# A change to a kernel

A Trainium2 kernel in raw Bass for eight cores. Each change is traced through the code before it is run; then its result is given, and at the end why.

## The inputs

From the reference program:

~~~python
D_MODEL = 1024
BATCH = 16
SEQ = 2048
DEPTH = 2
CHUNK = 64
Q_BLOCK = 128
N_MIXERS = 2
N_RET_LAYERS = (DEPTH + 1) // 2
N_MLA_LAYERS = DEPTH // 2
RMS_EPS = 1e-6
ROPE_THETA = 10000.0
RET_HEADS = D_MODEL // 256
RET_QK_DIM = 256
RET_V_DIM = 2 * D_MODEL // RET_HEADS
RET_GAMMA_BASE = -5.0
MLA_HEADS = D_MODEL // 128
MLA_Q_RANK = 384
MLA_KV_RANK = D_MODEL // 4
MLA_NOPE_DIM = 128
MLA_ROPE_DIM = 64
MLA_V_DIM = 128
MLA_QK_DIM = MLA_NOPE_DIM + MLA_ROPE_DIM
MASK_VALUE = -1e30
FFN_DIM = 2816
CONV_WIDTH = 3
kernel_name = "hybrid_retention_mla_convffn_trunk"
def setup_inputs(seed: int = 0) -> dict:
    key = jax.random.key(seed)
    ks = jax.random.split(key, 20)
    def dense(k, lead, fan_in, fan_out):
        return jax.random.normal(k, (lead, fan_in, fan_out), jnp.float32) * (fan_in ** -0.5)
    def gain(k, shape):
        return 1.0 + 0.01 * jax.random.normal(k, shape, jnp.float32)
    R, M, L = N_RET_LAYERS, N_MLA_LAYERS, DEPTH
    ret_in_width = 2 * RET_HEADS * RET_QK_DIM + 2 * RET_HEADS * RET_V_DIM
    mla_in_width = MLA_Q_RANK + MLA_KV_RANK + MLA_ROPE_DIM
    return {
        "x": jax.random.normal(ks[0], (BATCH, SEQ, D_MODEL), jnp.float32),
        "ret_norm": gain(ks[1], (R, D_MODEL)),
        "ret_w_in": dense(ks[2], R, D_MODEL, ret_in_width),
        "ret_gn": gain(ks[3], (R, RET_HEADS, RET_V_DIM)),
        "ret_w_out": dense(ks[4], R, RET_HEADS * RET_V_DIM, D_MODEL),
        "mla_norm": gain(ks[5], (M, D_MODEL)),
        "mla_w_in": dense(ks[6], M, D_MODEL, mla_in_width),
        "mla_q_norm": gain(ks[7], (M, MLA_Q_RANK)),
        "mla_w_qb": dense(ks[8], M, MLA_Q_RANK, MLA_HEADS * MLA_QK_DIM),
        "mla_kv_norm": gain(ks[9], (M, MLA_KV_RANK)),
        "mla_w_kvb": dense(ks[10], M, MLA_KV_RANK, MLA_HEADS * (MLA_NOPE_DIM + MLA_V_DIM)),
        "mla_q_head_norm": gain(ks[11], (M, MLA_QK_DIM)),
        "mla_k_head_norm": gain(ks[12], (M, MLA_QK_DIM)),
        "mla_w_out": dense(ks[13], M, MLA_HEADS * MLA_V_DIM, D_MODEL),
        "ffn_norm": gain(ks[14], (L, D_MODEL)),
        "ffn_w_in": dense(ks[15], L, D_MODEL, 2 * FFN_DIM),
        "ffn_conv_w": jax.random.normal(ks[16], (L, CONV_WIDTH, FFN_DIM), jnp.float32) * (CONV_WIDTH ** -0.5),
        "ffn_conv_b": 0.01 * jax.random.normal(ks[17], (L, FFN_DIM), jnp.float32),
        "ffn_w_out": dense(ks[18], L, FFN_DIM, D_MODEL),
    }
~~~

## The kernel

This version passes the check below. Parts that the changes do not touch are left out, as marked.

~~~python
import numpy as np
from contextlib import ExitStack
import concourse.bass as bass
import concourse.mybir as mybir
from concourse.bass_utils import run_bass_kernel_spmd
F32 = mybir.dt.float32
BF16 = mybir.dt.bfloat16
AF = mybir.ActivationFunctionType
ALU = mybir.AluOpType
D = 1024
S = 2048
NC8 = 8
# ... lines 13 to 41 left out
    for G in range(2):
# ... lines 43 to 54 left out
def pack_weights(inp):
# ... lines 56 to 82 left out
    for G in range(2):
# ... lines 84 to 92 left out
    for name, (kc, cols) in weight_shapes().items():
        assert w[name].shape == (128, kc, cols), name
        parts.append(np.ascontiguousarray(w[name], dtype=np.float32).reshape(-1))
# ... lines 96 to 99 left out
def pack_params(inp):
# ... lines 101 to 108 left out
    for half in range(2):
        p[64 * half:64 * half + 64, P_QHR] = inp['mla_q_head_norm'][0][128:192]
        p[64 * half:64 * half + 64, P_KHR] = inp['mla_k_head_norm'][0][128:192]
# ... lines 112 to 117 left out
def const_tables():
# ... lines 119 to 124 left out
    mrope = np.stack([np.cos(ang), np.sin(ang)], axis=1).astype(np.float32)
    lg = np.log1p(-2.0 ** (-5.0 - np.arange(4, dtype=np.float64)))
    tok = (np.arange(16)[None, :] * 128 + np.arange(128)[:, None] - 1024).astype(np.float64)
    gtab = np.zeros((128, 2, 16, 4), np.float64)
    gtab[:, 0] = np.exp(-lg[None, None, :] * tok[:, :, None])
    gtab[:, 1] = np.exp(lg[None, None, :] * tok[:, :, None]) * 256.0 ** -0.5
    j = np.arange(128)[:, None]
    i = np.arange(128)[None, :]
    rmask = np.zeros((128, 4, 128), np.float64)
    for h in range(4):
        rmask[:, h] = np.where(j <= i, 1.0, np.where(j // 64 == i // 64, np.exp(lg[h] * 2.0 * (j - i)), 0.0))
    misc = np.zeros((128, 384), np.float32)
    misc[:, 0:128] = np.eye(128, dtype=np.float32)
    misc[:, 128:256] = np.where(j // 64 <= i // 64, 0.0, -30000.0)
    for half in range(2):
        for i in range(32):
            misc[64 * half + 32 + i, 256 + 64 * half + i] = -1.0
            misc[64 * half + i, 256 + 64 * half + 32 + i] = 1.0
    return rrope, mrope, gtab.astype(np.float32), rmask.astype(np.float32), misc
class Sig:
    def __init__(self, nc, es, name, table):
        self.handle = es.enter_context(nc.semaphore(name))
        self.count = 0
        self.known = table
        self.seen_now = {}
    def up(self, event, by=1):
        self.count += by
        self.seen_now[event] = self.count
        return self.handle, by
    def also(self, event):
        self.seen_now[event] = self.count
    def at(self, event):
        if self.known is None:
            return self.handle, 0
        return self.handle, self.known[event]
class Queue:
    def __init__(self, engine):
        self.engine = engine
        self.passed = {}
    def wait_ge(self, handle, value):
        if self.passed.get(handle.name, 0) < value:
            self.passed[handle.name] = value
            self.engine.wait_ge(handle, value)
SIGNALS = ('const', 'pe_norm', 'pe_ssq', 'pe_g', 'pe_a', 'pe_y',
           'act_sq', 'act_ln', 'act_rstd', 'act_base', 'act_silu',
           'dve_h', 'dve_tap', 'dve_halo', 'dve_u', 'dve_x', 'dve_sqs',
           'pe_rq', 'pe_rk', 'pe_rv', 'pe_rg', 'pe_rs', 'pe_ro', 'pe_rst',
# ... lines 172 to 182 stand in the diff
    order = []
    for s in range(2):
        L = s * 4
        for h in range(4):
            last = 4 * h + 3
            order.append(('rq%d' % h, ('pe_rq', (L, last))))
            order.append(('rk%d' % h, ('pe_rk', (L, last))))
            order.append(('rv%da' % h, ('pe_rv', (L, last, 3))))
            order.append(('rv%db' % h, ('pe_rv', (L, last, 3))))
            order.append(('rg%da' % h, ('pe_rg', (L, last, 3))))
            order.append(('rg%db' % h, ('pe_rg', (L, last, 3))))
            order.append(('ro%da' % h, ('pe_y', (L, last, 3))))
            order.append(('ro%db' % h, ('pe_y', (L, last, 7))))
        order += ffn_order(L + 1, 0)
        L = s * 4 + 2
        for i in range(3):
            order.append(('mi%d' % i, ('pe_in', (L, 3, 2 * i + 1))))
        order.append(('mq00', ('pe_q', (L, 6, 2))))
        order.append(('mkv0', ('pe_v', (L, 0, 15))))
        order.append(('mq01', ('pe_q', (L, 7, 2))))
        order.append(('mo00', ('pe_y', (L, 0, 3, 7))))
        order.append(('mo01', ('pe_y', (L, 0, 3, 7))))
        order.append(('mq10', ('pe_q', (L, 14, 2))))
        order.append(('mq11', ('pe_q', (L, 15, 2))))
        order.append(('mkv1', ('pe_v', (L, 1, 15))))
        order.append(('mo10', ('pe_y', (L, 1, 3, 7))))
        order.append(('mo11', ('pe_y', (L, 1, 3, 7))))
        order += ffn_order(L + 1, 1)
    return order
def ffn_order(L, l):
    order = []
    for T in range(2):
        for f in range(NF):
            order.append(('f%di%d' % (l, f), ('pe_a', (L, T, f))))
        for d in range(8):
            order.append(('f%do%d_0' % (l, d), ('pe_y', (L, T, d, 1))))
            order.append(('f%do%d_1' % (l, d), ('pe_y', (L, T, d, 1))))
    return order
def emit(tables):
    nc = bass.Bass("TRN2", target_bir_lowering=False)
    widx, wtot = weight_index()
    xin = nc.dram_tensor("xin", [2, 128, 8, S], F32, kind="ExternalInput").ap()
    wts = nc.dram_tensor("wts", [wtot], F32, kind="ExternalInput").ap()
    prm_d = nc.dram_tensor("prm", [128, NPRM], F32, kind="ExternalInput").ap()
    rrope_d = nc.dram_tensor("rrope", [128, 2, S], F32, kind="ExternalInput").ap()
    mrope_d = nc.dram_tensor("mrope", [128, 2, S], F32, kind="ExternalInput").ap()
    gtab_d = nc.dram_tensor("gtab", [128, 2, 16, 4], F32, kind="ExternalInput").ap()
# ... lines 230 to 233 left out
    sig = {}
    for name in (SIGNALS + DMA_SIGNALS + tuple('ring%d' % i for i in range(RING))
                 + tuple('%s%d%d' % (way, ti, q) for way in ('xi', 'xo') for ti in range(4) for q in range(4))):
        sig[name] = Sig(nc, es, 's_' + name, None if tables is None else tables[name])
# ... lines 238 to 252 left out
    identb = place("identb", [128, 128], BF16)
    negmb = place("negmb", [128, 128], BF16)
# ... lines 255 to 302 left out
    m_P = place("m_P", [128, 3, 512], BF16)
# ... lines 304 to 327 left out
    psum = es.enter_context(nc.psum_tensor("psum", [128, 8, 512], F32))
    te, ve, ac, po, sy = nc.tensor, nc.vector, nc.scalar, nc.gpsimd, nc.sync
    pe, dve, act, pool, sp = Queue(te), Queue(ve), Queue(ac), Queue(po), Queue(sy)
# ... lines 331 to 333 left out
    pe_pos = {}
# ... lines 335 to 341 left out
    def pe_up(name, event):
        pe_pos[(name, event)] = len(pe_pos)
        return sig[name].up(event)
# ... lines 345 to 369 left out
    def act_squares(L, ti, cs=range(8)):
        if (L, ti) in norm_before:
# ... lines 372 to 376 left out
    def pe_norm(L, ti, bank, squared='act_sq'):
# ... lines 378 to 380 left out
        if added_up(L, ti):
            pe.wait_ge(*sig['dve_sqs'].at((L, ti)))
            mm = te.matmul(psum[:, bank, :], ones[:], sqs[:, ti % 2, :], start=True, stop=True)
        else:
            for c in range(8):
                pe.wait_ge(*sig[squared].at((L, ti, c)))
                mm = te.matmul(psum[:, bank, :], ones[:], sq8[:, c, :], start=c == 0, stop=c == 7)
        mm.then_inc(*pe_up('pe_norm', (L, ti)))
# ... lines 389 to 391 left out
        before = norm_before[(L, ti)]
# ... lines 393 to 406 left out
    def dve_norm(L, ti, cs=range(8)):
# ... lines 408 to 416 left out
    def pe_ffn(L, l):
        for T in range(2):
            for f in range(NF):
                w = weight('f%di%d' % (l, f))
                g0 = 4 * ((T * NF + f) % 2)
                for tt in range(2):
                    take(g0 + tt)
                    for c in range(8):
                        pe.wait_ge(*sig['dve_h'].at((L, T * 2 + tt, c)))
                        mm = te.matmul(psum[:, g0 + tt, :], w[:, c, 128:256], hT[:, T * 2 + tt, c, :],
                                       start=c == 0, stop=c == 7)
                    free[g0 + tt] = sig['dve_tap'].at((L, T, f, 'last'))
                mm.then_inc(*pe_up('pe_g', (L, T, f)))
                for tt in range(2):
                    take(g0 + 2 + tt)
                    for c in range(8):
                        mm = te.matmul(psum[:, g0 + 2 + tt, :], w[:, c, 0:128], hT[:, T * 2 + tt, c, :],
                                       start=c == 0, stop=c == 7)
                    free[g0 + 2 + tt] = sig['dve_u'].at((L, T, f))
                mm.then_inc(*pe_up('pe_a', (L, T, f)))
# ... lines 437 to 439 left out
            for i in range(16):
# ... lines 441 to 447 left out
                for kk in range(NF):
                    pe.wait_ge(*sig['dve_u'].at((L, T, kk)))
                    mm = te.matmul(psum[:, b, :], wo[kk // 11][:, kk % 11, :], f_u[:, kk, tt * 512:(tt + 1) * 512],
                                   start=kk == 0, stop=kk == NF - 1)
                mm.then_inc(*pe_up('pe_y', (L, T, d, tt)))
# ... lines 453 to 550 left out
    def pe_ret_ssq(L, ti, bank):
# ... lines 552 to 554 left out
        for b in range(4):
            for c in range(8):
                pe.wait_ge(*sig['act_sq'].at((L, ti, c)))
                mm = te.matmul(psum[:, bank, b:b + 1], sq8[:, c, b * 128:(b + 1) * 128], ones[:, 0:1],
                               start=c == 0, stop=c == 7)
        mm.then_inc(*pe_up('pe_ssq', (L, ti)))
# ... lines 561 to 570 left out
    def pe_ret_qk(L, m, which, half):
        h, it = m // 4, m % 4
        name = ('pe_rq', 'pe_rk')[which]
        if it == 0 and half == 0:
            ret_w[which] = weight(('rq%d', 'rk%d')[which] % h)
        b = ret_take((L, m, 'qk', which, half))
        assert b == 4 + 2 * which + half
        for c in range(8):
            pe.wait_ge(*sig['dve_h'].at((L, it, c)))
            mm = te.matmul(psum[:, b, :], ret_w[which][:, c, half * 128:(half + 1) * 128], hT[:, it, c, :],
                           start=c == 0, stop=c == 7)
        if half == 1:
            mm.then_inc(*pe_up(name, (L, m)))
        free[b] = sig['dve_rt'].at((L, m, which))
    def pe_ret_vg(L, m, which, blk):
        h, it = m // 4, m % 4
# ... lines 587 to 590 left out
        for c in range(8):
            mm = te.matmul(psum[:, b, :], hT[:, it, c, blk * 128:(blk + 1) * 128],
                           ret_w[(which, 'ab'[c // 4])][:, c % 4, :], start=c == 0, stop=c == 7)
        mm.then_inc(*pe_up(('pe_rv', 'pe_rg')[which], (L, m, blk)))
        free[b] = sig[('act_rv', 'act_rg')[which]].at((L, m, blk))
    def pe_ret_s(L, a):
# ... lines 597 to 599 left out
        for c in range(4):
            cols = slice(c * 128, (c + 1) * 128)
            for half in range(2):
                mm = te.matmul(psum[:, 3, cols], r_k[:, a % 2, half, cols], r_q[:, a % 2, half, cols],
                               start=half == 0, stop=half == 1)
        mm.then_inc(*pe_up('pe_rs', (L, a)))
# ... lines 606 to 608 left out
    def pe_ret_out(L, a, c):
        first = a % 4 == 0 and c == 0
# ... lines 611 to 613 left out
        if not first:
            old = 4 * a + c - 1
            pe.wait_ge(*sig['act_rst'].at((L, old)))
            for half in range(2):
                te.matmul(psum[:, b, :], r_q[:, a % 2, half, cols], r_st[:, old % 2, half, :],
                          start=half == 0, stop=False)
        pe.wait_ge(*sig['dve_rp'].at((L, a)))
        pe.wait_ge(*sig['act_rv'].at((L, a, c)))
        te.matmul(psum[:, b, :], r_P[:, c, :], r_v[:, a % 2, c, :], start=first, stop=True
                  ).then_inc(*pe_up('pe_ro', (L, a, c)))
# ... lines 624 to 627 left out
        if first:
            take(0)
            take(1)
        for half in range(2):
            mm = te.matmul(psum[:, half, :], r_kt[:, a % 2, c, half * 128:(half + 1) * 128], r_v[:, a % 2, c, :],
                           start=first, stop=True, skip_group_check=True)
        mm.then_inc(*pe_up('pe_rst', (L, 4 * a + c)))
        free[0] = free[1] = sig['act_rst'].at((L, 4 * a + c))
    def pe_ret_y(L, y, d):
# ... lines 637 to 641 left out
        for vc in range(4):
            pe.wait_ge(*sig['act_rut'].at((L, y, vc)))
            mm = te.matmul(psum[:, b, :], w[:, vc, (d % 4) * 128:(d % 4 + 1) * 128], r_uT[:, y % 2, vc, :],
                           start=vc == 0, stop=vc == 3)
        mm.then_inc(*pe_up('pe_y', (L, y, d)))
# ... lines 647 to 701 left out
        h, it = m // 4, m % 4
# ... lines 703 to 711 left out
        it = m % 4
# ... lines 713 to 798 left out
        it = y % 4
# ... lines 800 to 833 left out
    def pool_ret_r(L, ti):
        blk = slice(4 * ti, 4 * ti + 4)
        loads_until(pe_pos[('pe_ssq', (L, ti))])
# ... lines 837 to 839 left out
        po.tensor_tensor(out=r_r[:, blk], in0=r_ms[:, blk], in1=r_half[:], op=ALU.pow
                         ).then_inc(*sig['pool_r'].up((L, ti, 'r')))
        pool.wait_ge(*sig['pool_r'].at((L, ti, 'r')))
        po.tensor_tensor(out=r_r2[:, blk], in0=r_r[:, blk], in1=r_r[:, blk], op=ALU.mult
                         ).then_inc(*sig['pool_r'].up((L, ti, 'r2')))
        po.tensor_tensor(out=r_sc[:, blk, :], in0=gtab[:, 1, blk, :],
# ... lines 846 to 848 left out
        po.tensor_tensor(out=r_vs[:, blk, :], in0=gtab[:, 0, blk, :],
                         in1=r_r2[:, blk].unsqueeze(2).broadcast_to([128, 4, 4]), op=ALU.mult
                         ).then_inc(*sig['pool_r'].up((L, ti)))
    def pool_ret_rs(L, a, c):
        k = a % 2
        blk = (a % 4) * 4 + c
        loads_until(pe_pos[('pe_ro', (L, a, c))])
# ... lines 856 to 858 left out
        po.tensor_scalar(out=r_rs[:, 0, k, c:c + 1], in0=r_ss[:, k, c:c + 1], scalar1=1.0 / 512, scalar2=EPS,
                         op0=ALU.mult, op1=ALU.add).then_inc(*sig['pool_rs'].up((L, a, c, 'ms')))
        pool.wait_ge(*sig['pool_rs'].at((L, a, c, 'ms')))
        po.tensor_tensor(out=r_rs[:, 1, k, c:c + 1], in0=r_rs[:, 0, k, c:c + 1], in1=r_half[:, 0:1], op=ALU.pow
                         ).then_inc(*sig['pool_rs'].up((L, a, c, 'pow')))
        pool.wait_ge(*sig['pool_rs'].at((L, a, c, 'pow')))
        po.tensor_tensor(out=r_rs[:, 2, k, c:c + 1], in0=r_rs[:, 1, k, c:c + 1], in1=r_sc[:, blk, a // 4:a // 4 + 1],
# ... lines 866 to 883 left out
    def pe_mla_isum(L, tt, which, b):
# ... lines 885 to 887 left out
        for k in ks:
            pe.wait_ge(*sig['act_in'].at((L, tt, k)))
            mm = te.matmul(psum[:, b, :], ones[:], m_sqi[:, k, :], start=k == ks[0], stop=k == ks[-1])
        mm.then_inc(*pe_up('pe_isum', (L, tt, which)))
        free[b] = sig['act_iln'].at((L, tt, which))
    def pe_mla_krot(L, tt, b, b2):
# ... lines 894 to 897 left out
        te.matmul(psum[:, b, :], rotb[:], m_xgk[:], start=True, stop=True).then_inc(*pe_up('pe_rot', (L, 'k', tt)))
# ... lines 899 to 901 left out
        for blk in range(4):
            mm = te.matmul(psum[:, b2, blk:blk + 1], m_sqi[:, 5, blk * 128:(blk + 1) * 128], ones[:, 0:1],
                           start=True, stop=True)
        mm.then_inc(*pe_up('pe_kr2', (L, tt)))
        free[b2] = sig['dve_kr2'].at((L, tt))
    def pe_mla_in(L):
        wi = [weight('mi%d' % i) for i in range(3)]
        n = 0
        for tt in range(4):
            for fc in range(6):
# ... lines 912 to 915 left out
                for c in range(8):
                    pe.wait_ge(*sig['dve_h'].at((L, tt, c)))
                    mm = te.matmul(psum[:, b, :], wi[fc // 2][:, c, (fc % 2) * 128:(fc % 2 + 1) * 128], hT[:, tt, c, :],
                                   start=c == 0, stop=c == 7)
                mm.then_inc(*pe_up('pe_in', (L, tt, fc)))
# ... lines 921 to 939 left out
    steps = [(G, it, hl, jb) for G in range(2) for it in range(4) for hl in range(4) for jb in range(4 * it + 4)]
    NS = len(steps)
    step_no = {st: n for n, st in enumerate(steps)}
    def phase_of(n):
        G, it, hl, jb = steps[n]
# ... lines 945 to 952 left out
    def q_pieces(n):
        ph = phase_of(n)
        if ph == 8:
            return []
        i = n - phase_first[ph]
        length = phase_last[ph] - phase_first[ph] + 1
        out = []
        for u, j, eighth in ((ph + 2, 7, 0), (ph + 3, 0, 1), (ph + 3, 1, 2), (ph + 3, 2, 3), (ph + 2, 5, 4), (ph + 3, 3, 5),
                             (ph + 3, 4, 6), (ph + 3, 6, 7)):
            if u < 16 and eighth * length // 8 == i:
                out.append((u, j))
        return out
# ... lines 965 to 968 left out
    def y_pieces(n):
        G, it, hl, jb = steps[n]
        r = n - step_no[(G, it, 0, 0)]
# ... lines 972 to 974 left out
    misc_bank = {}
    mla_w = {}
    def misc(key, bank=None):
        b = bank
        if b is None:
            b = 6 + misc_next[0] % 2
            misc_next[0] += 1
        misc_bank[key] = b
        take(b)
        return b
    def pe_mla_qpart(L, u, part, bank=None):
        G, it, p = unit(u)
        if it == 0 and part == 0:
            mla_w[('q', G, p)] = weight('mq%d%d' % (G, p))
        w = mla_w[('q', G, p)]
        b = misc((L, u, 'q', part), bank)
        c0 = (256, 0, 128)[part]
        for k in range(3):
            pe.wait_ge(*sig['dve_c'].at((L, it, k)))
            mm = te.matmul(psum[:, b, :], w[:, k, c0:c0 + 128], m_cq(it)[:, k, :], start=k == 0, stop=k == 2)
        mm.then_inc(*pe_up('pe_q', (L, u, part)))
        free[b] = sig['dve_qf'].at((L, u, part))
    def pe_mla_qsum(L, u, head, bank=None):
        b = misc((L, u, 'sum', head), bank)
        pe.wait_ge(*sig['act_qsq'].at((L, u, 1 + head)))
        te.matmul(psum[:, b, :], ones[:], m_sqq[:, 1 + head, :], start=True, stop=False)
        te.matmul(psum[:, b, :], half_ones[:, head, :], m_sqq[:, 0, :], start=False, stop=True
                  ).then_inc(*pe_up('pe_qs', (L, u, head)))
        free[b] = sig['act_qln'].at((L, u, head))
    def pe_mla_qrot(L, u):
        b = misc((L, u, 'rot'))
        pe.wait_ge(*sig['dve_xg'].at((L, u, 1)))
        te.matmul(psum[:, b, :], rotb[:], m_xg[:], start=True, stop=True).then_inc(*pe_up('pe_rot', (L, u)))
        free[b] = sig['dve_t'].at((L, u))
    def pe_mla_y(L, G, it, d):
        if it == 0 and d == 0:
            mla_w['o'] = [weight('mo%d%d' % (G, p)) for p in range(2)]
        w = mla_w['o']
        b = misc((L, G, it, 'y', d))
        for hl in range(4):
            pe.wait_ge(*sig['turn_o%d' % (hl % 2)].at((L, G, it, hl)))
            mm = te.matmul(psum[:, b, :], w[hl // 2][:, hl % 2, d * 128:(d + 1) * 128], m_oT[:, hl, :],
                           start=hl == 0, stop=hl == 3)
        mm.then_inc(*pe_up('pe_y', (L, G, it, d)))
        free[b] = sig['dve_x'].at((L, G, it, d))
    def pe_mla_s(L, n):
        G, it, hl, jb = steps[n]
# ... lines 1022 to 1028 stand in the diff
        pe.wait_ge(*sig['dve_qn'].at((L, u, head)))
        pe.wait_ge(*sig['dve_qr'].at((L, u)))
# ... lines 1031 to 1039 stand in the diff
        G, it, hl, jb = steps[n]
# ... lines 1041 to 1057 stand in the diff
    def pe_mla_k(L, G, hl, tt, b):
        pe.wait_ge(*sig['dve_c'].at((L, tt, 4)))
        for c in range(2):
            mm = te.matmul(psum[:, b, :], mla_w['kv'][:, c, hl * 128:(hl + 1) * 128], m_ckv(tt)[:, c, :],
                           start=c == 0, stop=c == 1)
        mm.then_inc(*pe_up('pe_k', (L, G, hl, tt)))
        free[b] = sig['dve_kn'].at((L, G, hl, tt))
    def pe_mla_ksum(L, G, i):
        hl, tt = i // 4, i % 4
        if i == 0:
            take(5)
        pe.wait_ge(*sig['act_ksq'].at((L, G, hl, tt)))
        for blk in range(4):
            col = (tt * 4 + blk) * 4 + hl
            mm = te.matmul(psum[:, 5, col:col + 1], m_P[:, i % 3, blk * 128:(blk + 1) * 128], ones[:, 0:1],
                           start=True, stop=True)
        mm.then_inc(*pe_up('pe_ks', (L, G, hl, tt)))
        free[5] = sig['dve_kt'].at((L, G))
    def pe_mla_v(L, G, tb):
        b = (16 + tb) % 5
        take(b)
        for c in range(2):
            mm = te.matmul(psum[:, b, :], m_ckv(tb // 4)[:, c, (tb % 4) * 128:(tb % 4 + 1) * 128],
                           mla_w['kv'][:, c, 512:1024], start=c == 0, stop=c == 1)
        mm.then_inc(*pe_up('pe_v', (L, G, tb)))
        free[b] = v_done(L, G, tb)
    def kv_pieces(G, i):
        return ({0: [(0, 6), (0, 7)], 3: [(0, 5)], 4: [(1, 0)], 6: [(1, 1)], 8: [(1, 2)], 10: [(1, 3)], 12: [(1, 4)],
                 14: [(1, 6), (1, 7)], 17: [(1, 5)], 19: [(2, 0)], 21: [(2, 1)], 23: [(2, 2)], 26: [(2, 3)], 28: [(2, 4)],
                 31: [(2, 6)]},
                {1: [(10, 7)], 4: [(10, 5)], 17: [(11, 0)], 19: [(11, 1)], 21: [(11, 2)], 24: [(11, 3)], 26: [(11, 4)],
                 30: [(11, 6)]})[G].get(i, [])
    def kv_y(G, i):
        return i - 8 if G == 1 and 8 <= i < 16 else None
    def pe_mla_qpiece(L, u, j):
        if j < 3:
            pe_mla_qpart(L, u, j)
        elif j < 5:
            pe_mla_qsum(L, u, j - 3)
        elif j == 5:
            pe_mla_qrot(L, u)
    def pe_mla_last(L):
        w = mla_w['o']
        ms = {}
        for hls, ds in (((0, 1, 2), range(5)), ((3,), range(5)), ((0, 1, 2, 3), range(5, 8))):
            for d in ds:
                if hls[0] == 0:
                    ms[d] = misc((L, 1, 3, 'y', d), (0, 1, 2, 6, 7, 3, 4, 5)[d])
                for hl in hls:
                    pe.wait_ge(*sig['turn_o%d' % (hl % 2)].at((L, 1, 3, hl)))
                    mm = te.matmul(psum[:, ms[d], :], w[hl // 2][:, hl % 2, d * 128:(d + 1) * 128], m_oT[:, hl, :],
                                   start=hl == 0, stop=hl == 3)
                if hls[-1] == 3:
                    mm.then_inc(*pe_up('pe_y', (L, 1, 3, d)))
                    free[ms[d]] = sig['dve_x'].at((L, 1, 3, d))
    def pe_mla_kv(L, G):
        mla_w['kv'] = weight('mkv%d' % G)
        for i in range(32):
# ... lines 1116 to 1124 left out
            for u, j in kv_pieces(G, i):
                pe_mla_qpiece(L, u, j)
    def pe_mla(L):
        pe_mla_in(L)
        misc_next[0] = 0
        for G in range(2):
            pe_mla_kv(L, G)
            last = step_no[(G, 3, 3, 15)]
            pe_mla_s(L, last - 159)
            pe_mla_s(L, last - 158)
            for n in range(last - 159, last + 1):
# ... lines 1136 to 1138 left out
                for d in y_pieces(n):
                    pe_mla_y(L, *tile_before(*steps[n][:2]), d)
                for u, j in q_pieces(n):
                    pe_mla_qpiece(L, u, j)
                if steps[n] == (1, 3, 1, 8):
                    pe_norm(L + 1, 0, misc((L, 'norm', 0)), 'pool_sq')
                if steps[n] == (1, 3, 3, 4):
                    pe_norm(L + 1, 1, misc((L, 'norm', 1)), 'pool_sq')
        pe_mla_last(L)
    def act_mla_in(L):
        act_squares(L, 2)
        for tt in range(4):
            for fc in range(5):
                act.wait_ge(*sig['pe_in'].at((L, tt, fc)))
                if tt > 0:
                    act.wait_ge(*sig['pe_isum'].at((L, tt - 1, fc // 3)))
# ... lines 1155 to 1158 left out
            act.wait_ge(*sig['pe_in'].at((L, tt, 5)))
            if tt > 0:
                act.wait_ge(*sig['pe_kr2'].at((L, tt - 1)))
# ... lines 1162 to 1177 left out
    def act_mla_irstd(L, tt, which):
        act.wait_ge(*sig['pe_isum'].at((L, tt, which)))
# ... lines 1180 to 1188 left out
    def act_mla_qsq(L, u, part):
        act.wait_ge(*sig['dve_qf'].at((L, u, part)))
        if u > 0:
            act.wait_ge(*sig['pe_qs'].at((L, u - 1, 1 if part != 1 else 0)))
# ... lines 1193 to 1196 left out
    def act_mla_qrstd(L, u, head):
        act.wait_ge(*sig['pe_qs'].at((L, u, head)))
# ... lines 1199 to 1219 left out
    def act_mla_kv(L, G):
        for i in range(32):
            if i < 16:
                hl, tt = i // 4, i % 4
                act.wait_ge(*sig['pe_k'].at((L, G, hl, tt)))
                if i >= 3:
                    act.wait_ge(*sig['pe_ks'].at((L, G, (i - 3) // 4, (i - 3) % 4)))
                elif G == 1:
                    act.wait_ge(*sig['pe_pv'].at((L, step_no[(0, 3, 3, 15)])))
                ac.activation(out=m_P[:, i % 3, :], in_=psum[:, i % 5, :], func=AF.Square
                              ).then_inc(*sig['act_ksq'].up((L, G, hl, tt)))
            elif (i - 16) % 3 != 2:
                tb = i - 16
                act.wait_ge(*sig['pe_v'].at((L, G, tb)))
                if G == 0:
                    act.wait_ge(*sig['dve_one'].at(L))
# ... lines 1236 to 1239 left out
            for u, j in kv_pieces(G, i):
                act_mla_qpiece(L, u, j)
    def act_mla_p(L, n):
        G, it, hl, jb = steps[n]
        n_ = 512 - max(jb * 128 - it * 512, 0)
        act.wait_ge(*sig['pe_s'].at((L, n)))
        act.wait_ge(*sig['dve_kscale'].at((L, G)))
        if n >= 3:
            act.wait_ge(*sig['pe_pv'].at((L, n - 3)))
        ac.activation(out=m_P[:, n % 3, 0:n_], in_=psum[:, n % 3, 0:n_], func=AF.Exp, scale=m_rk[:, jb, hl:hl + 1]
                      ).then_inc(*sig['act_p'].up((L, n)))
    def act_mla(L):
        act_mla_in(L)
        for G in range(2):
            act_mla_kv(L, G)
            last = step_no[(G, 3, 3, 15)]
            act_mla_p(L, last - 159)
            act_mla_p(L, last - 158)
            for n in range(last - 159, last + 1):
                if n + 2 <= last:
                    act_mla_p(L, n + 2)
                for u, j in q_pieces(n):
                    act_mla_qpiece(L, u, j)
                if steps[n] == (1, 3, 1, 10):
                    act.wait_ge(*sig['dve_qn'].at((L, 15, 1)))
                    act_rstd(L + 1, 0)
                if steps[n] == (1, 3, 3, 6):
                    act_rstd(L + 1, 1)
    def dve_mla_in(L):
        dve.wait_ge(*sig['dve_u'].at((L - 1, 1, NF - 1)))
        ve.memset(m_kr[64:128, 0, :], 0.0).then_inc(*sig['dve_one'].up((L, 'a')))
        ve.memset(m_kr[0:64, 1, :], 0.0).then_inc(*sig['dve_one'].up((L, 'b')))
        for tt in range(4):
            for fc in range(5):
# ... lines 1274 to 1277 left out
                if tt == 0 or (tt == 1 and which == 1):
                    dve.wait_ge(*sig['pe_in'].at((L, tt, 5)))
# ... lines 1280 to 1285 left out
            dve.wait_ge(*sig['pe_rot'].at((L, 'k', tt)))
# ... lines 1287 to 1293 left out
            dve.wait_ge(*sig['pe_kr2'].at((L, tt)))
# ... lines 1295 to 1304 left out
        ve.memset(m_v[:, :, :, 128:129], 1.0).then_inc(*sig['dve_one'].up(L))
    def dve_mla_qf(L, u, part):
        dve.wait_ge(*sig['pe_q'].at((L, u, part)))
# ... lines 1308 to 1316 left out
    def dve_mla_xg(L, u, head):
        rows = slice(64 * head, 64 * head + 64)
        dve.wait_ge(*sig['act_qrstd'].at((L, u, head)))
        dve.wait_ge(*sig['dve_qf'].at((L, u, 2)))
        if u > 0:
            dve.wait_ge(*sig['dve_qr'].at((L, u - 1)))
        ve.scalar_tensor_tensor(out=m_xg[rows, :], in0=m_qfr[rows, :], scalar=prm[rows, P_QHR:P_QHR + 1],
                                in1=m_rq[rows, head, :], op0=ALU.mult, op1=ALU.mult
                                ).then_inc(*sig['dve_xg'].up((L, u, head)))
    def dve_mla_qn(L, u, head):
        if u >= 3:
            dve.wait_ge(*sig['pe_s'].at((L, phase_last[u - 3])))
        ve.scalar_tensor_tensor(out=m_qn[:, u % 3, head, :], in0=m_qfn[:, head, :], scalar=prm[:, P_QHN:P_QHN + 1],
                                in1=m_rq[:, head, :], op0=ALU.mult, op1=ALU.mult
                                ).then_inc(*sig['dve_qn'].up((L, u, head)))
    def dve_mla_qrot(L, u):
        G, it, p = unit(u)
        j = 4 + G * 4 + it
        dve.wait_ge(*sig['in_mrope%d' % (j % 2)].at((L, j)))
        dve.wait_ge(*sig['pe_rot'].at((L, u)))
        ve.tensor_tensor(out=m_t[:, 1, :], in0=psum[:, misc_bank[(L, u, 'rot')], :], in1=m_rope[:, j % 2, 1, :],
                         op=ALU.mult).then_inc(*sig['dve_t'].up((L, u)))
        dve.wait_ge(*sig['dve_t'].at((L, u)))
        dve.wait_ge(*sig['pool_t'].at((L, u)))
        if u >= 3:
            dve.wait_ge(*sig['pe_s'].at((L, phase_last[u - 3])))
        ve.tensor_tensor(out=m_qr[:, u % 3, :], in0=m_t[:, 0, :], in1=m_t[:, 1, :], op=ALU.add
                         ).then_inc(*sig['dve_qr'].up((L, u)))
    def dve_mla_qpiece(L, u, j):
        if j < 3:
            dve_mla_qf(L, u, j)
        elif j == 6:
            dve_mla_xg(L, u, 0)
            dve_mla_xg(L, u, 1)
        elif j == 7:
            dve_mla_qn(L, u, 0)
            dve_mla_qn(L, u, 1)
        elif j == 5:
            dve_mla_qrot(L, u)
    def dve_mla_y(L, G, it, d):
        x = xT[:, d, it * 512:(it + 1) * 512]
        dve.wait_ge(*sig['pe_y'].at((L, G, it, d)))
        if G == 1:
            dve.wait_ge(*sig['dve_x'].at((L, 0, it, d)))
        ve.tensor_tensor(out=x, in0=x, in1=psum[:, misc_bank[(L, G, it, 'y', d)], :], op=ALU.add
                         ).then_inc(*sig['dve_x'].up((L, G, it, d)))
        if G == 1:
            sig['dve_x'].also((L, 'tile', it, d))
            if d == 7:
                sig['dve_x'].also((L, 'tile', it))
# ... lines 1367 to 1376 stand in the diff
        if hl >= 2:
            dve.wait_ge(*sig['turn_o%d' % (hl % 2)].at((L, G, it, hl - 2)))
        elif tile_before(G, it):
            dve.wait_ge(*sig['turn_o%d' % (hl % 2)].at((L,) + tile_before(G, it) + (hl + 2,)))
        ve.tensor_tensor(out=m_o[:, hl % 2, 2 * half:2 * half + 2, :], in0=o[:, :, 0:128],
                         in1=m_rec[:, use, :].unsqueeze(2).broadcast_to([128, 2, 128]), op=ALU.mult
                         ).then_inc(*sig['dve_o'].up((L, G, it, hl, half)))
    def dve_mla_kv(L, G):
        before = step_no[(0, 3, 3, 15)]
        for i in range(32):
            tb = i - 16
            if i < 16:
                hl, tt = i // 4, i % 4
                dve.wait_ge(*sig['act_ksq'].at((L, G, hl, tt)))
                if G == 1:
                    dve.wait_ge(*sig['pe_s'].at((L, before)))
                ve.tensor_scalar(out=m_kn[:, hl, tt * 512:(tt + 1) * 512], in0=psum[:, i % 5, :],
                                 scalar1=prm[:, P_KHN:P_KHN + 1], scalar2=None, op0=ALU.mult
                                 ).then_inc(*sig['dve_kn'].up((L, G, hl, tt)))
            elif tb % 3 == 2:
                dve.wait_ge(*sig['pe_v'].at((L, G, tb)))
                ve.tensor_copy(out=m_v[:, tb, :, 0:128], in_=psum[:, (16 + tb) % 5, :].rearrange("p (h d) -> p h d", h=4)
                               ).then_inc(*sig['dve_v'].up((L, G, tb)))
            if i == 18:
                dve.wait_ge(*sig['pe_ks'].at((L, G, 3, 3)))
                if G == 1:
                    dve.wait_ge(*sig['act_p'].at((L, before)))
                ve.tensor_tensor(out=m_rt[:], in0=psum[:, 5, 0:64].rearrange("p (a b) -> p a b", a=16),
                                 in1=m_kr2[:].unsqueeze(2).broadcast_to([128, 16, 4]), op=ALU.add
                                 ).then_inc(*sig['dve_kt'].up((L, G)))
            if i == 24:
                dve.wait_ge(*sig['act_krstd'].at((L, G)))
                ve.tensor_scalar(out=m_rk[:], in0=m_rk[:], scalar1=float(192.0 ** -0.5), scalar2=None, op0=ALU.mult
                                 ).then_inc(*sig['dve_kscale'].up((L, G)))
            if kv_y(G, i) is not None:
                dve_mla_y(L, 0, 3, kv_y(G, i))
            for u, j in kv_pieces(G, i):
                dve_mla_qpiece(L, u, j)
    def dve_mla(L):
        dve_mla_in(L)
        for G in range(2):
            dve_mla_kv(L, G)
            last = step_no[(G, 3, 3, 15)]
            for n in range(last - 159, last + 1):
                G, it, hl, jb = steps[n]
                if jb == 4 * it + 1:
                    dve_mla_o(L, G, it, hl, 0)
                if jb == 4 * it + 3:
                    dve_mla_o(L, G, it, hl, 1)
                for d in y_pieces(n):
                    dve_mla_y(L, *tile_before(G, it), d)
                for u, j in q_pieces(n):
                    dve_mla_qpiece(L, u, j)
                if steps[n] == (1, 3, 1, 13):
                    dve_norm(L + 1, 0, range(0, 4))
                if steps[n] == (1, 3, 2, 1):
                    dve_norm(L + 1, 0, range(4, 8))
                if steps[n] == (1, 3, 3, 9):
                    dve_norm(L + 1, 1, range(0, 4))
                if steps[n] == (1, 3, 3, 12):
# ... lines 1437 to 1442 stand in the diff
        pool.wait_ge(*sig['in_mrope%d' % (j % 2)].at((L, j)))
        pool.wait_ge(*sig['dve_xg'].at((L, u, 1)))
        pool.wait_ge(*sig['dve_qr'].at((L, u - 1)) if u > 0 else sig['dve_kr'].at((L, 3)))
        po.tensor_tensor(out=m_t[:, 0, :], in0=m_xg[:], in1=m_rope[:, j % 2, 0, :], op=ALU.mult
                         ).then_inc(*sig['pool_t'].up((L, u)))
    def pool_squares(L, ti):
        loads_until(pe_pos[('pe_s', (L - 1, step_no[(1, 3, 2 * ti, 0)]))])
        pool.wait_ge(*sig['dve_qn'].at((L - 1, 15, 1)))
        pool.wait_ge(*norm_sum_done(*norm_before[(L, ti)]))
        x_ready(pool, L, ti)
        for c in range(8):
            x = xT[:, c, ti * 512:(ti + 1) * 512]
            po.tensor_tensor(out=sq8[:, c, :], in0=x, in1=x, op=ALU.mult).then_inc(*sig['pool_sq'].up((L, ti, c)))
    def pe_program():
        for s in range(2):
            L = 4 * s
            pe_ret(L)
            pe_ffn(L + 1, 0)
            pe_mla(L + 2)
            pe_ffn(L + 3, 1)
    def act_program():
        act.wait_ge(*sig['in_prm'].at('done'))
        for s in range(2):
            L = 4 * s
            act_ret(L)
            act_ffn(L + 1, 0)
            act_mla(L + 2)
            act_ffn(L + 3, 1)
        for ti in range(4):
            for part in range(4):
                act.wait_ge(*sig['xo%d%d' % (ti, part)].at(1))
    def dve_program():
        ve.memset(ones[:], 1.0).then_inc(*sig['const'].up('ones'))
        ve.memset(half_ones[:], 0.0).then_inc(*sig['const'].up('zero'))
        dve.wait_ge(*sig['const'].at('zero'))
        ve.memset(half_ones[0:64, 0, :], 1.0).then_inc(*sig['const'].up('a'))
        ve.memset(half_ones[64:128, 1, :], 1.0).then_inc(*sig['const'].up('b'))
        ve.memset(r_half[:], -0.5).then_inc(*sig['const'].up('half'))
        dve.wait_ge(*sig['in_prm'].at('done'))
        dve_ret_h(0, 0, range(8))
        for s in range(2):
            L = 4 * s
            dve_ret(L)
            dve_ffn(L + 1, 0)
            dve_mla(L + 2)
            dve_ffn(L + 3, 1)
    def dve_constants():
        dve.wait_ge(*sig['in_misc'].at('done'))
        ve.tensor_copy(out=identb[:], in_=c_misc[:, 0:128]).then_inc(*sig['const'].up('ident'))
        ve.tensor_copy(out=negmb[:], in_=c_misc[:, 128:256]).then_inc(*sig['const'].up('negm'))
        ve.tensor_copy(out=rotb[:], in_=c_misc[:, 256:384]).then_inc(*sig['const'].up('done'))
    next_load = [0]
    def load():
        i = next_load[0]
        name = order[i][0]
        off, (kc, cols) = widx[name]
        n = kc * cols
        po.dma_start(out=ring[:, i % RING, 0:n], in_=wts[off:off + 128 * n].rearrange("(p n) -> p n", p=128),
                     max_dma_last_dim=8192).then_inc(*sig['ring%d' % (i % RING)].up(i, 16))
        next_load[0] += 1
    def loads_until(position):
        while next_load[0] < len(order):
            i = next_load[0]
            if i >= RING:
                which, key = order[i - RING][1]
                if position is not None and pe_pos[(which, key)] > position:
                    return
                pool.wait_ge(*sig[which].at(key))
            load()
    def pool_program():
        load()
        pool.wait_ge(*sig['xi01'].at(0))
        load()
        pool.wait_ge(*sig['xi03'].at(0))
        loads_until(-1)
        pool.wait_ge(*sig['const'].at('half'))
        pool.wait_ge(*sig['in_gtab'].at('done'))
# ... lines 1520 to 1527 stand in the diff
    def sp_rope(L, m):
        it = m % 4
        sy.dma_start(out=r_cs[:, m % 2, :, :], in_=rrope_d[:, :, it * 512:(it + 1) * 512]
                     ).then_inc(*sig['in_rope%d' % (m % 2)].up((L, m), 16))
    def sp_turn_k(L, m):
        if m >= 2:
            sp.wait_ge(*(sig['pe_ro'].at((L, m - 2, 3)) if m % 4 == 1 else sig['pe_rst'].at((L, 4 * m - 5))))
        for half in range(2):
            sp.wait_ge(*sig['dve_rk'].at((L, m) if half else (L, m, 0)))
            sy.dma_start_transpose(out=r_kt[:, m % 2, :, half * 128:(half + 1) * 128], in_=r_k[:, m % 2, half, :]
                                   ).then_inc(*sig['turn_k%d' % (m % 2)].up((L, m), 16))
    def sp_turn_u(L, a):
        if a >= 2:
            sp.wait_ge(*sig['pe_y'].at((L, a - 2, 7)))
        for c in range(4):
            sp.wait_ge(*sig['dve_ru'].at((L, a, c)))
            sy.dma_start_transpose(out=r_uT[:, a % 2, :, c * 128:(c + 1) * 128], in_=r_u[:, c, :]
                                   ).then_inc(*sig['turn_u%d' % (a % 2)].up((L, a), 16))
    def sp_mrope(L, j):
        it = j % 4
        if j >= 6:
            sp.wait_ge(*sig['dve_qr'].at((L, 2 * (j - 6) + 1)))
        elif j >= 2:
            sp.wait_ge(*sig['dve_t'].at((L, 'k', j - 2)))
        sy.dma_start(out=m_rope[:, j % 2, :, :], in_=mrope_d[:, :, it * 512:(it + 1) * 512]
                     ).then_inc(*sig['in_mrope%d' % (j % 2)].up((L, j), 16))
    def sp_turn_o(L, G, it, hl):
        if tile_before(G, it):
            sp.wait_ge(*sig['pe_y'].at((L,) + tile_before(G, it) + (7,)))
        sp.wait_ge(*sig['dve_o'].at((L, G, it, hl, 1)))
        sy.dma_start_transpose(out=m_oT[:, hl, :].rearrange("p (b t) -> p b t", b=4),
                               in_=m_o[:, hl % 2, :, :].rearrange("p b d -> p (b d)")
                               ).then_inc(*sig['turn_o%d' % (hl % 2)].up((L, G, it, hl), 16))
    def sp_x(s, ti, part):
        ts = slice(ti * 512, (ti + 1) * 512)
        sy.dma_start(out=xT[:, 2 * part:2 * part + 2, ts], in_=xin[s][:, 2 * part:2 * part + 2, ts]
                     ).then_inc(*sig['xi%d%d' % (ti, part)].up(s, 16))
    def sp_store(s, ti, part):
        L = 4 * s + 3
        ts = slice(ti * 512, (ti + 1) * 512)
        sp.wait_ge(*sig['dve_x'].at((L, 'tile', ti, 2 * part + 1)))
        sy.dma_start(out=xout[s][:, 2 * part:2 * part + 2, ts], in_=xT[:, 2 * part:2 * part + 2, ts]
                     ).then_inc(*sig['xo%d%d' % (ti, part)].up(s, 16))
    def sp_program():
        sp_x(0, 0, 0)
        sy.dma_start(out=prm[:], in_=prm_d).then_inc(*sig['in_prm'].up('done', 16))
        for part in range(1, 4):
            sp_x(0, 0, part)
        sy.dma_start(out=gtab[:], in_=gtab_d).then_inc(*sig['in_gtab'].up('done', 16))
# ... lines 1577 to 1621 left out
        for ti in range(4):
# ... lines 1623 to 1641 left out
def kernel(**inp):
# ... lines 1643 to 1652 left out
    for c in range(NC8):
        in_maps.append({"xin": xl[c * nseq:(c + 1) * nseq], "wts": wts, "prm": prm, "rrope": rrope,
                        "mrope": mrope, "gtab": gtab, "rmask": rmask, "misc": misc})
    res = run_bass_kernel_spmd(nc, in_maps, core_ids=list(range(NC8)))
# ... lines 1657 to 1659 left out
~~~

## The check

Each version is built for the chip and then run in the instruction-level simulator with its race detector on. The run must end, and the outputs must be finite and agree with the reference within bounds. A version can fail by a data race, a semaphore race, a deadlock, NaN or inf, wrong values, a read of memory that it has not written, or a refusal by the build. The simulator fills memory that was never written with NaN and refuses most reads of bytes that still belong to an earlier tile.

## Change 1, to the kernel above

~~~diff
--- before.py
+++ after.py
@@ -172,11 +172,11 @@
            'act_rv', 'act_rg', 'act_gsq', 'act_rst', 'act_rut',
            'dve_ms', 'dve_rt', 'dve_rq', 'dve_rk', 'dve_rp', 'dve_ru',
            'pool_r', 'pool_rs',
-           'pe_in', 'pe_isum', 'pe_kr2', 'pe_rot', 'pe_k', 'pe_ks', 'pe_v', 'pe_q', 'pe_qs', 'pe_s', 'pe_pv', 'pe_o',
+           'pe_in', 'pe_isum', 'pe_kr2', 'pe_rot', 'pe_k', 'pe_ks', 'pe_v', 'pe_q', 'pe_qs', 'pe_s', 'pe_pv',
            'act_in', 'act_iln', 'act_irstd', 'act_xg', 'act_ksq', 'act_kln', 'act_krstd', 'act_v', 'act_qsq', 'act_qln',
            'act_qrstd', 'act_p',
            'dve_c', 'dve_kr2', 'dve_t', 'dve_kr', 'dve_kn', 'dve_kt', 'dve_kscale', 'dve_v', 'dve_qf', 'dve_qn', 'dve_xg',
-           'dve_qr', 'dve_rec', 'dve_o', 'dve_one', 'pool_sq', 'pool_t')
+           'dve_qr', 'dve_rec', 'dve_o', 'dve_one', 'pool_sq', 'pool_t', 'pool_mask')
 DMA_SIGNALS = ('in_prm', 'in_misc', 'in_gtab', 'in_rmask', 'in_rope0', 'in_rope1', 'in_mrope0', 'in_mrope1',
                'turn_k0', 'turn_k1', 'turn_u0', 'turn_u1', 'turn_o0', 'turn_o1')
 def weight_order():
@@ -1022,7 +1022,6 @@
         u, head = phase_of(n), hl % 2
         b = n % 3
         c0 = max(jb * 128 - it * 512, 0)
-        diag = jb >= 4 * it
         take(b)
         pe.wait_ge(*sig['dve_kn'].at((L, G, hl, jb // 4)))
         pe.wait_ge(*sig['dve_kr'].at((L, jb // 4)))
@@ -1031,9 +1030,7 @@
         te.matmul(psum[:, b, 0:512 - c0], m_kn[:, hl, jb * 128:(jb + 1) * 128], m_qn[:, u % 3, head, c0:512],
                   start=True, stop=False)
         mm = te.matmul(psum[:, b, 0:512 - c0], m_kr[:, head, jb * 128:(jb + 1) * 128], m_qr[:, u % 3, c0:512],
-                       start=False, stop=not diag)
-        if diag:
-            mm = te.matmul(psum[:, b, 0:128], identb[:], negmb[:], start=False, stop=True)
+                       start=False, stop=True)
         mm.then_inc(*pe_up('pe_s', (L, n)))
         free[b] = sig['act_p'].at((L, n))
     def pe_mla_pv(L, n):
@@ -1041,17 +1038,18 @@
         c0 = max(jb * 128 - it * 512, 0)
         pe.wait_ge(*sig['act_p'].at((L, n)))
         pe.wait_ge(*v_done(L, G, jb))
-        for ib in range(c0 // 128, 4):
+        first = c0 // 128
+        for ib in list(range(first + 1, 4)) + [first] if jb > 4 * it and first > 0 else range(first, 4):
             use = ((G * 4 + it) * 4 + hl) * 2 + ib // 2
             b = 3 + use % 3
             o_banks[(L, G, it, hl, ib // 2)] = b
             if jb == 0 and ib % 2 == 0:
                 take(b)
+            if jb >= 4 * it and ib == first:
+                pe.wait_ge(*sig['pool_mask'].at((L, n)))
             mm = te.matmul(psum[:, b, (ib % 2) * 129:(ib % 2) * 129 + 129],
                            m_P[:, n % 3, ib * 128 - c0:ib * 128 - c0 + 128], m_v[:, jb, hl, :],
                            start=jb == 0 and ib % 2 == 0, stop=jb == 4 * it + ib, skip_group_check=True)
-            if jb == 4 * it + ib and ib == 1:
-                mm.then_inc(*pe_up('pe_o', (L, G, it, hl, 0)))
             if ib % 2 == 1:
                 free[b] = sig['dve_o'].at((L, G, it, hl, ib // 2))
         mm.then_inc(*pe_up('pe_pv', (L, n)))
@@ -1367,10 +1365,7 @@
     def dve_mla_o(L, G, it, hl, half):
         o = psum[:, o_banks[(L, G, it, hl, half)], 0:258].rearrange("p (b d) -> p b d", b=2)
         use = (((G * 4 + it) * 4 + hl) * 2 + half) % 3
-        if half == 0:
-            dve.wait_ge(*sig['pe_o'].at((L, G, it, hl, 0)))
-        else:
-            dve.wait_ge(*sig['pe_pv'].at((L, step_no[(G, it, hl, 4 * it + 3)])))
+        dve.wait_ge(*sig['pe_pv'].at((L, step_no[(G, it, hl, 4 * it + 1 + 2 * half)])))
         ve.reciprocal(out=m_rec[:, use, :].unsqueeze(2), in_=o[:, :, 128:129]
                       ).then_inc(*sig['dve_rec'].up((L, G, it, hl, half)))
         dve.wait_ge(*sig['dve_rec'].at((L, G, it, hl, half)))
@@ -1437,6 +1432,30 @@
                     dve_norm(L + 1, 1, range(4, 8))
         for d in range(8):
             dve_mla_y(L, 1, 3, d)
+    def pool_mla(L):
+        units = []
+        for G in range(2):
+            for i in range(32):
+                for u, j in kv_pieces(G, i):
+                    if j == 5:
+                        if G == 1:
+                            pool.wait_ge(*sig['pool_mask'].at((L, step_no[(0, 3, 3, 15)])))
+                        pool_mla_t(L, u)
+                        units.append(u)
+            for n in range(160 * G, 160 * G + 160):
+                g, it, hl, jb = steps[n]
+                if jb >= 4 * it:
+                    loads_until(pe_pos[('pe_s', (L, n))])
+                    pool.wait_ge(*sig['act_p'].at((L, n)))
+                    if units:
+                        pool.wait_ge(*sig['pool_t'].at((L, units[-1])))
+                    po.memset(m_P[64:128, n % 3, 0:64], 0.0).then_inc(*sig['pool_mask'].up((L, n)))
+                masked = [k for k in range(160 * G, n + 1) if steps[k][3] >= 4 * steps[k][1]]
+                for u, j in q_pieces(n):
+                    if j == 5:
+                        pool.wait_ge(*sig['pool_mask'].at((L, masked[-1])))
+                        pool_mla_t(L, u)
+                        units.append(u)
     def pool_mla_t(L, u):
         j = 4 + u // 8 * 4 + u % 8 // 2
         loads_until(pe_pos[('pe_rot', (L, u))])
@@ -1520,8 +1539,7 @@
         for s in range(2):
             L = 4 * s
             pool_ret(L)
-            for u in range(16):
-                pool_mla_t(L + 2, u)
+            pool_mla(L + 2)
             pool_squares(L + 3, 0)
             pool_squares(L + 3, 1)
         loads_until(None)
~~~

### Trace

1. The hunks, in order.
 - Signals: `pe_o` goes, `pool_mask` comes.
 - `pe_mla_s`: the `identb`/`negmb` matmul on PSUM bank n % 3 goes; the `m_kr` matmul now stops the group.
 - `pe_mla_pv`: on diagonal steps the order of `ib` changes, a wait on `pool_mask` precedes block `first`, and the `pe_o` increment goes.
 - `dve_mla_o`: both halves wait `pe_pv` at jb = 4·it + 1 + 2·half.
 - New `pool_mla`: Pool memsets `m_P[64:128, n % 3, 0:64]`, interleaved with `pool_mla_t` and `loads_until`.
 - `pool_program`: the loop over 16 `pool_mla_t` becomes `pool_mla(L + 2)`, still followed by the two `pool_squares` calls.

2. Is the memset the same mask? `misc[:, 128:256] = np.where(j // 64 <= i // 64, 0.0, -30000.0)` is -30000 only for j in 64..127 and i in 0..63. Partitions are keys j, columns are queries i. On diagonal steps c0 = (jb − 4·it)·128, so the diagonal block occupies columns 0..127 of the slot. Writing 0 at partitions 64..127, columns 0..63 gives what exp(-30000 + s) gave. Before the memset the unmasked exp value sits there, and only Pool touches it before the read of block `first`. Values agree. The memset is SBUF only, so Pool may execute it.

3. PSUM groups in `pe_mla_s`. The first matmul has `start=True`, the second now `stop=True`. The Trainium skill's page on PSUM says the last flag has no effect on the bits. The increment of `pe_s` moves to the `m_kr` matmul. This closes.

4. Order in `pe_mla_pv`. For it = 0, jb = 0: `range(0, 4)`, the wait comes at ib = 0 and both banks start at ib 0 and 2. For it = 0, jb = 2: [3, 2], wait before ib = 2. For it = 3, jb = 13: first = 1, order [2, 3, 1]. For jb = 15: [3]. Start flags are set only at jb = 0, where the order is natural, so no bank is started after it was accumulated. The last matmul issued carries `pe_pv`, and matmuls complete in program order on the TensorE page. Blocks above `first` read columns 128 and up, disjoint from the memset.

5. `dve_mla_o` half 0 needs ib 0 and 1 finished: these end at jb = 4·it and 4·it + 1. `step_no[(G, it, hl, 4 * it + 1)]` is that step. Half 1 at 4·it + 3 is unchanged. DVE calls half 0 at `jb == 4 * it + 1`, so the wait fits the place. It closes.

6. Races on `m_P`. Write by ACT: `act_p(n)`. Pool: `pool.wait_ge(*sig['act_p'].at((L, n)))` before the memset. PE waits `pool_mask` for n before block `first`, and its last matmul increments `pe_pv(n)` after that. ACT's next write to the slot waits `pe_pv(n − 3)`. In G = 1, the key squares wait `pe_pv` of step 159. Every pair is ordered.

7. Semaphores and keys. `pool_mask` rises only on Pool, by 1 per memset, and the value awaited is the recorded count. `masked[-1]` is never empty: steps 0 and 160 have it = 0, so jb = 0 is diagonal. `units` goes 0, 1 in the first kv phase, 2 to 9 in phases 0 to 7, 10 in the second kv phase, then 11 to 15, provided phases go by head pairs (the body of `phase_of` is left out). That is the old order.

8. Can Pool stall on a mask while PE needs a weight? `loads_until(pe_pos[('pe_s', (L, n))])` loads, in ring order, up to the first slot not released by `pe_s(n)`, and `act_p(n)` needs PE only up to `pe_s(n)` plus `pe_pv(n − 3)`. A weight released later is loaded at Pool's next visit, and the mask itself does not need it. `pool_mla_t(u)` waits `dve_xg(u, 1)`, issued at piece 6 in an earlier phase than piece 5. No cycle inside this part.

9. Can Pool's work after the masks be needed before the masks end? The consumer in `pe_mla`:
 `if steps[n] == (1, 3, 1, 8): pe_norm(L + 1, 0, misc((L, 'norm', 0)), 'pool_sq')`.
 In `pe_norm` the second branch waits `sig[squared].at((L, ti, c))`, here `pool_sq` for c = 0..7. The sole increments printed for `pool_sq` are in `pool_squares`, and `pool_program` calls it after `pool_mla(L + 2)` returns. `pool_mla` runs n up to 319, step (1, 3, 3, 15).

10. The steps with numbers. G = 1 starts at 160; tiles it = 0, 1, 2 take 16, 32 and 48 steps, so it = 3 starts at 256. Step (1, 3, 1, 8) is 256 + 16 + 8 = 280. The next mask after head 0 (268..271) is (1, 3, 1, 12), n = 284. Pool stands at `act_p(284)`, which waits `pe_s(284)`. The starting pair `last - 159`, `last - 158` and ACT's `act_mla_p(L, n + 2)` show S two steps ahead; PE's lines 1136 to 1138 are left out, but the same lead puts `pe_s(284)` in iteration 282. Even a lead of three would put it in 281, after the norm at the end of iteration 280.

11. So PE in iteration 280 waits for `pool_sq((L + 1, 0, 0))`. Pool would raise it only after the memsets for 284..287, 300..303 and 316..319. Those wait `act_p`, which wait `pe_s` from a PE that is stopped. The cycle is PE → Pool → ACT → PE. Before the change Pool went from `pool_mla_t` for u = 15, which belongs to phase 13, straight to `pool_squares`, with nothing of steps 284 and later in front of it.

12. Could `added_up(L, ti)` send `pe_norm` down the `dve_sqs` branch? Its body is left out. The call passes `'pool_sq'`, which only the other branch reads, and Pool fills `sq8` piece by piece exactly for that branch's eight matmuls. `pool_squares` also keeps its own `loads_until` at step (1, 3, 0, 0), which shows squares meant to run around tile 3. The branch with `pool_sq` is the one that fits the printed code. The second call, at (1, 3, 3, 4), has the same fault.

13. Weighing. Mask values, block order, `m_P` ordering and the counts all close. The one fault is that Pool's in-order queue puts both `pool_squares` behind masks that need PE past the point where it waits for those squares. It is met on every schedule, at step 280 of the first MLA layer, with no earlier race found. The forecast is a hang.

Verdict before the run: it deadlocks (chance of passing: 4 in 100).

### Result

The version deadlocked.

~~~text
DeadlockException: Deadlock detected!
simulate(): machine quiescent with 5 timeline(s) still parked — deadlock:
  Core 0: PE waits for PL, PL waits for ACT, ACT waits for PE.
  Core 0: PE is stuck at I-9137 (EventSemaphore, just before kernel.py:387): s_pool_sq (Sem175) is 0 and must be >= 1. PL I-36538 (TensorTensor, kernel.py:1474) would add 1, but comes 27 instructions after I-36511, where PL is stuck; 31 more instructions would add to it.
  Core 0: PL is stuck at I-36511 (EventSemaphore, just before kernel.py:1452): s_act_p (Sem159) is 283 and must be >= 285. ACT I-26124 (Activation, kernel.py:1247) would add 1, but comes 2 instructions after I-26122, where ACT is stuck; 356 more instructions would add to it.
  Core 0: ACT is stuck at I-26122 (EventSemaphore, just before kernel.py:1247): s_pe_s (Sem146) is 283 and must be >= 284. PE I-9154 (Matmult, kernel.py:1032) would add 1, but comes 17 instructions after I-9137, where PE is stuck; 356 more instructions would add to it.
  Core 0: DVE is stuck at I-32008 (EventSemaphore, just before kernel.py:1369): s_pe_pv (Sem147) is 281 and must be >= 286. PE I-9159 (Matmult, kernel.py:1050) would add 1, but comes 22 instructions after I-9137, where PE is stuck; 358 more instructions would add to it.
  Core 0: SP is stuck at I-38225 (EventSemaphore, just before kernel.py:1576): s_dve_o (Sem173) is 58 and must be >= 60. DVE I-32012 (TensorTensor, kernel.py:1376) would add 1, but comes 4 instructions after I-32008, where DVE is stuck; 69 more instructions would add to it.
~~~

## Trying a fix

Step 11 found this cycle. PE at line 387 needs `s_pool_sq` 1; Pool at line 1452 needs `s_act_p` 285, its value for step 284; ACT needs `s_pe_s` 284. Both `pool_squares` calls must stand between masks, each ahead of the first mask that its norm blocks.

~~~diff
--- before.py
+++ after.py
@@ -1445,4 +1445,6 @@
             for n in range(160 * G, 160 * G + 160):
                 g, it, hl, jb = steps[n]
+                if steps[n] in ((1, 3, 0, 0), (1, 3, 2, 0)):
+                    pool_squares(L + 1, hl // 2)
                 if jb >= 4 * it:
                     loads_until(pe_pos[('pe_s', (L, n))])
@@ -1541,6 +1543,4 @@
             pool_ret(L)
             pool_mla(L + 2)
-            pool_squares(L + 3, 0)
-            pool_squares(L + 3, 1)
         loads_until(None)
     def sp_rope(L, m):
~~~

Squares 0 now queue at step 256, after mask 255 and before the norm at 280; squares 1 queue at 288, after mask 287 and that norm, before the norm at 308. Their printed load positions are the same steps, so neither needs later PE work. `pool_sq` counts keep their order. The risk is a left-out wait in `x_ready` or `norm_sum_done`, or a race hidden behind the hang; both look small. Chance of passing: 88 in 100.

The patched version failed with a data race.

~~~text
RaceCondition: Serialization hazard (Pool instruction with Q7 core 0 writing SBUF partitions 64-79 then Pool instruction with Q7 core 4 writing SBUF partitions 64-79): the earlier instruction is Pool instruction #467 and engine Pool is only synchronized with Pool instructions through #464 when the current instruction issues; two Q7 cores both reading, or both writing, the same 16 SBUF partitions at the same time can corrupt data and hang the Pool engine (seen on trn2 hardware). Make the Pool engine wait for the earlier instruction's completion before it issues the current one.
Earlier instruction:
I-36502 :  PL Memset out=[dt.bfloat16@m_P_87_set+98304:[[1536, 64], [1, 64]]] mode=Const constant=0  update:S[s_pool_mask]++1
Current instruction:
[cut]
~~~

### A second try, on top of the first

The first cause held: PE's deadlock no longer shows, but its patch fell short by putting squares beside masks unwaited. The memset out starts at partition 64, so Q7 core 0 writes 64-79; a 128-partition instruction gives those partitions to core 4. Memset #467 is unconfirmed: Pool has synchronized only through #464. The current instruction is cut; it is likely the first `tensor_tensor` of `pool_squares`, which waits for no `pool_mask`. `pool_mla` guards `pool_mla_t` on both sides, but the moved calls on neither. A repair needs the mask of n - 1 before squares: 255 and 287, both diagonal. It also needs square c = 7 finished before the next memset, at 268 or 300, whose `units[-1]` wait covers only `pool_t`. Waits beside the call cover both directions and both calls.

~~~diff
--- before.py
+++ after.py
@@ -1446,5 +1446,7 @@
                 g, it, hl, jb = steps[n]
                 if steps[n] in ((1, 3, 0, 0), (1, 3, 2, 0)):
+                    pool.wait_ge(*sig['pool_mask'].at((L, n - 1)))
                     pool_squares(L + 1, hl // 2)
+                    pool.wait_ge(*sig['pool_sq'].at((L + 1, hl // 2, 7)))
                 if jb >= 4 * it:
                     loads_until(pe_pos[('pe_s', (L, n))])
~~~

Each memset-to-squares and squares-to-memset boundary now has a completion wait, at 256 and at 288. Both waits name work already queued earlier on Pool, so they add no cycle, and they leave every count unchanged. After mask 319 the next Pool compute is in retention, behind `pe_ssq`, which follows PE's mask wait. A hidden wait or an unseen overlap in left-out Pool code remains the risk, and weighs little. Chance of passing: 89 in 100.

The patched version passed the check.

The pass confirms that the calls at 256 and 288 end the deadlock and that the waits on both sides clear the Q7 hazard; it was not run on a chip. The run that raced did not yet show that the deadlock was gone, since it may have stopped before PE reached step 280. It cures both faults, but no run tested either wait alone. That `pe_ssq` protects the next retention rests partly on left-out lines.

## Why change 1 failed

Two rules decide the case. An engine's stream stops at its unmet wait, so work that others await may not queue behind work that needs what they do only past that wait; this comes from the code and the first message. Formerly no mask stood between Pool's last `pool_mla_t` and the squares. A chip would hang too, since these are real semaphore waits (not run).

Pool's order does not prevent it; the Trainium skill's page on GPSIMD says that consecutive Pool instructions are no barrier between cores. The printed Pool operands in the passing kernel all start at partition 0, which kept them clear of it. The memset at 64 brings it in, and by the printed lines the late squares behind mask 319 had it as well, hidden by the hang (the bodies of `x_ready` and `norm_sum_done` are left out).

The trace in hindsight. Steps 9 to 11 decided the deadlock.

Step 2, "gives what exp(-30000 + s) gave": ACT applies `scale=m_rk[...]`, so it was exp(m_rk·(s − 30000)).

Step 8, "issued at piece 6 in an earlier phase than piece 5": false for u = 0 and 1, whose pieces fall in one kv loop (0 then 3; 14 then 17).

Step 10's two-step lead and step 12's `added_up` branch rested on left-out lines. The message settles both: `s_pe_s` stopped at 283, and PE stood on `s_pool_sq`. Step 12's second fault, at n = 308, was not reached; the patched version lacks it, because the squares of tile 1 are queued at n = 288.

Step 13, "The one fault": there was a second. Steps 6 and 7 order the tiles and the counts, but no step compares the memset's start partition with that of the Pool work beside it.

To carry over. When work tied to later steps is added to an engine's stream ahead of existing work, list what other engines await from that existing work, and check that the new work's inputs depend on nothing that stands behind such a wait.
